# A change to a kernel

A Trainium2 kernel in Tile. Each change is traced through the code before it is run; then its result is given, and at the end why.

## The inputs

From the reference program:

~~~python
D_MODEL = 1024
BATCH = 1
SEQ = 512
DEPTH = 1
DEC_BATCH = 1
DEC_SEQ = 64
PAST_LEN = 128
CHUNK = 64
Q_BLOCK = 128
EPS = 1e-6
NEG = -1e30
D_MLSTM = D_MODEL
H_M = 4
DH_M = D_MLSTM // H_M
CONV_W = 4
H_A = 8
NOPE = 128
ROPE = 64
V_DIM = 128
Q_LORA = 384
KV_LORA = 256
D_ATT = H_A * V_DIM
ROPE_THETA = 10000.0
ATT_SCALE = (NOPE + ROPE) ** -0.5
SPLITS = (D_MLSTM, D_MLSTM, H_M, H_M, D_MLSTM, D_MLSTM, Q_LORA, KV_LORA, ROPE, D_ATT, D_MODEL, D_MODEL)
N_IN = D_MLSTM * 4 + H_M * 2 + Q_LORA + KV_LORA + ROPE + D_ATT + D_MODEL * 2
kernel_name = "mlstm_mla_gated_hybrid_stream_step"
_drawn_inputs = setup_inputs
def setup_inputs(seed: int = 0) -> dict:
    key = jax.random.key(seed)
    ks = jax.random.split(key, 32)
    f32 = jnp.float32
    def nrm(k, shape, scale):
        return jax.random.normal(k, shape, f32) * scale
    def gain(k, shape):
        return 1.0 + 0.02 * jax.random.normal(k, shape, f32)
    b_i = nrm(ks[0], (DEPTH, H_M), 0.1)
    b_f = jnp.linspace(3.0, 6.0, H_M, dtype=f32)[None, :] + nrm(ks[1], (DEPTH, H_M), 0.1)
    return {
        "x_prompt": nrm(ks[2], (BATCH, SEQ, D_MODEL), 1.0),
        "x_sample": nrm(ks[3], (DEC_BATCH, DEC_SEQ, D_MODEL), 1.0),
        "cache_ckv": nrm(ks[4], (DEPTH, DEC_BATCH, PAST_LEN, KV_LORA), 1.0),
        "cache_kr": nrm(ks[5], (DEPTH, DEC_BATCH, PAST_LEN, ROPE), 1.0),
        "state_conv": nrm(ks[6], (DEPTH, DEC_BATCH, CONV_W - 1, D_MLSTM), 1.0),
        "state_C": nrm(ks[7], (DEPTH, DEC_BATCH, H_M, DH_M, DH_M), 0.5),
        "state_n": nrm(ks[8], (DEPTH, DEC_BATCH, H_M, DH_M), 0.5),
        "state_m": nrm(ks[9], (DEPTH, DEC_BATCH, H_M), 1.0),
        "norm_g": gain(ks[10], (DEPTH, D_MODEL)),
        "w_in": nrm(ks[11], (DEPTH, D_MODEL, N_IN), D_MODEL ** -0.5),
        "b_if": jnp.concatenate([b_i, b_f], axis=-1),
        "conv_w": nrm(ks[12], (DEPTH, CONV_W, D_MLSTM), CONV_W ** -0.5),
        "conv_b": nrm(ks[13], (DEPTH, D_MLSTM), 0.02),
        "wq_m": nrm(ks[14], (DEPTH, H_M, DH_M, DH_M), DH_M ** -0.5),
        "wk_m": nrm(ks[15], (DEPTH, H_M, DH_M, DH_M), DH_M ** -0.5),
        "hnorm_g": gain(ks[16], (DEPTH, H_M, DH_M)),
        "qn_g": gain(ks[17], (DEPTH, Q_LORA)),
        "w_uq": nrm(ks[18], (DEPTH, Q_LORA, H_A * (NOPE + ROPE)), Q_LORA ** -0.5),
        "kvn_g": gain(ks[19], (DEPTH, KV_LORA)),
        "w_ukv": nrm(ks[20], (DEPTH, KV_LORA, H_A * (NOPE + V_DIM)), KV_LORA ** -0.5),
        "g_qn": gain(ks[21], (DEPTH, NOPE)),
        "g_qr": gain(ks[22], (DEPTH, ROPE)),
        "g_kn": gain(ks[23], (DEPTH, NOPE)),
        "g_kr": gain(ks[24], (DEPTH, ROPE)),
        "w_pm": nrm(ks[25], (DEPTH, D_MLSTM, D_MODEL), D_MLSTM ** -0.5),
        "w_pa": nrm(ks[26], (DEPTH, D_ATT, D_MODEL), D_ATT ** -0.5),
        "w_out": nrm(ks[27], (DEPTH, D_MODEL, D_MODEL), D_MODEL ** -0.5),
    }
def setup_inputs(seed=0):
    import zlib
    import numpy as np
    out = dict(_drawn_inputs(seed))
    spreads = {}
    factors = {'cache_kr': 3.616,
     'hnorm_g': 8.0,
     'qn_g': 8.0,
     'kvn_g': 2.88,
     'g_qn': 8.0,
     'g_qr': 8.0,
     'g_kn': 8.0}
    for name, (base, spread) in spreads.items():
        noise = np.random.default_rng([zlib.crc32(name.encode()), seed]).standard_normal(out[name].shape)
        drawn = base * np.exp(spread * noise) if base else spread * noise
        out[name] = __import__('jax').numpy.asarray(drawn.astype(out[name].dtype))
    for name, factor in factors.items():
        out[name] = (out[name] * factor).astype(out[name].dtype)
    return out
~~~

## The kernel

This version passes the check below. Parts that the changes do not touch are left out, as marked.

~~~python
from contextlib import ExitStack
import concourse.bass as bass
from concourse import mybir
from concourse._compat import with_exitstack
F32 = mybir.dt.float32
F32R = mybir.dt.float32r
BF16 = mybir.dt.bfloat16
AF = mybir.ActivationFunctionType
ALU = mybir.AluOpType
AX = mybir.AxisListType
P = 128
D = 1024
SEQ, DEC, PAST = 512, 64, 128
T = SEQ + DEC
TK = SEQ + PAST + DEC
H_M, DH = 4, 256
H_A, NOPE, ROPE, VD = 8, 128, 64, 128
QL, KL = 384, 256
QH = NOPE + ROPE
KB = D // P
EPS = 1e-6
NEG = -1e30
SCALE = float(QH) ** -0.5
HT = T // 2
START = "X0 A Q X1 C0 X2 B C1 S X3 X4 T0 L T1 T3 C3 C2 C4 T2 R T4 G0 W J"
PLAN = "K0 Z0 H0 K1 H1 Z1 M1 H2 H3 K2 Z2 M2 H4 H5 K3 Z3 M3 H6 H7"
N_SA = 3
RING = 5
O_X, O_V, O_I, O_O, O_Z = 0, 1024, 2048, 2056, 3080
O_CQ, O_KV, O_ZA, O_GM, O_GA = 4104, 4488, 4808, 5832, 6856
TILES = [(0, 128), (128, 128), (256, 128), (384, 128), (512, 64)]
KTILES = [(0, 128), (128, 128), (256, 128), (384, 128), (512, 128), (640, 64)]
@with_exitstack
def layer(ctx: ExitStack, tc, A, O):
    nc = tc.nc
    act, dve, pool, pe, sp = nc.scalar, nc.vector, nc.gpsimd, nc.tensor, nc.sync
    PSUM = bass.MemoryType.PSUM
    def mkpool(es, name, bufs=1, **kw):
        return es.enter_context(tc.tile_pool(name=name, bufs=bufs, reuse_waits="tile", **kw))
    pst = mkpool(ctx, "pst", space=PSUM)
    psa = mkpool(ctx, "psa", N_SA, space=PSUM)
    psk = mkpool(ctx, "psk", 5 - N_SA, space=PSUM)
    drm = mkpool(ctx, "drm", space=bass.MemoryType.DRAM)
    const = mkpool(ctx, "const")
    hpool = mkpool(ctx, "hT")
    gp = mkpool(ctx, "gates")
    rawp = mkpool(ctx, "raw")
    tt = mkpool(ctx, "tt")
    wr = rawp
    def SA():
        return psa.tile([P, 512], F32, tag="sa", name="sa")
    def SK():
        return psk.tile([P, 512], F32, tag="sk", name="sk")
    HALVES = (slice(0, HT), slice(HT, T))
    ident = const.tile([P, P], F32, name="ident")
    sp.dma_start(ident, A["ident"])
    mhalf = const.tile([P, 8], F32, name="mhalf")
    dve.memset(mhalf, -0.5)
    def rsqrt_of(dst, ms, n):
        pool.tensor_tensor(dst, ms, mhalf[0:n, 0:dst.shape[-1]], op=ALU.pow)
    negrow = const.tile([1, 64], BF16, name="negrow")
    dve.memset(negrow, NEG)
    indrow = const.tile([1, P], BF16, name="indrow")
    dve.memset(indrow, 0.0)
    dve.memset(indrow[:, 0:64], 1.0)
    cols = const.tile([P, 82], F32, name="cols")
    gqn_c = const.tile([P, 1], F32, name="gqn_c")
    gkn_c = cols[:, 81:82]
    def load_cols(wp):
        rows = wp.tile([82, P], F32, name="rows")
# ... lines 71 to 81 left out
    hhi = hpool.tile([P, KB, T], F32R, name="hhi")
    hlo = hpool.tile([P, KB, T], F32R, name="hlo")
    def split_of(hi, lo, src, eng=None):
        act.copy(hi, src)
        (eng or dve).tensor_tensor(lo, src, hi.bitcast(F32), op=ALU.subtract)
    def wload(src, nk, n, wp, hi_tag, lo_tag, width, bufs):
        raw = rawp.tile([P, 2 * D], F32, tag="raw", name="raw", bufs=2)[:, 0:nk * n].rearrange("p (k c) -> p k c", k=nk)
        sp.dma_start(raw, src.rearrange("(k p) c -> p k c", p=P))
        out = []
        kk = width // n
        for k0 in range(0, nk, kk):
            ks = min(kk, nk - k0)
            w = [wp.tile([P, width], F32R, tag=t, name=t, bufs=bufs)[:, 0:ks * n].rearrange("p (k c) -> p k c", k=ks)
                 for t in (hi_tag, lo_tag)]
            split_of(*w, raw[:, k0:k0 + ks])
            out.append(w)
        return out
    def gemm_f(ps, w, x, nk, c0=0):
        whi, wlo = w
        xhi, xlo = x
        trip = [(a, b, k) for a, b in ((whi, xhi), (whi, xlo), (wlo, xhi)) for k in range(nk)]
        for j, sl in enumerate(HALVES):
            for n, (a, b, k) in enumerate(trip):
                pe.matmul(ps[j], a[:, k, c0:c0 + P], b[:, k, sl], start=(n == 0), stop=(n == len(trip) - 1))
    def both(hs, ks):
        for i, x in enumerate((hhi, hlo)):
            pool.tensor_copy(hs[:, ks, i * DEC:(i + 1) * DEC], x[:, ks, SEQ:T].bitcast(F32))
    def gemm_s(out, ws, x, t0):
        trip = [(a[:, k], k0 + k) for k0, w in ws for a in w for k in range(a.shape[1])]
        for i, (a, k) in enumerate(trip):
            pe.matmul(out, x[:, k, t0:t0 + P], a, start=(i == 0), stop=(i == len(trip) - 1))
    def gemm_t(out, w, x, nk, t0, L, c0, n):
        whi, wlo = w
        xhi, xlo = x
        trip = [(a, b, k) for a, b in ((whi, xhi), (whi, xlo), (wlo, xhi)) for k in range(nk)]
        for i, (a, b, k) in enumerate(trip):
            pe.matmul(out, b[:, k, t0:t0 + L], a[:, k, c0:c0 + n],
                      start=(i == 0), stop=(i == len(trip) - 1))
    def fold(dst, ps):
        dve.tensor_copy(dst, ps[DEC:P])
        dve.tensor_tensor(dst, dst, ps[0:DEC], op=ALU.add)
    hx = (hhi, hlo)
    ring = ["b0", "b1", "b2"]
    KH = KB // 2
    def bank(tag):
        return pst.tile([P, 512], F32, tag=tag, name=tag)[:, 0:HT]
    def MM():
        out = []
        for _ in range(2):
            ring.append(ring.pop(0))
            out.append(bank(ring[-1]))
        return out
    def combos(f11, f12, f21, f22, dst, eng):
        eng.tensor_tensor(f11, f12, f11, op=ALU.subtract)
        split_of(*dst[0], f11)
        eng.tensor_tensor(f12, f22, f12, op=ALU.subtract)
        eng.tensor_tensor(f22, f22, f11, op=ALU.subtract)
        split_of(*dst[1], f22)
        split_of(*dst[2], f12)
        eng.tensor_tensor(f21, f21, f22, op=ALU.subtract)
        split_of(*dst[3], f21)
    def spair(wd, col, X, ct):
        raw = rawp.tile([P, 2 * D], F32, tag="raw", name="raw", bufs=2).rearrange("p (k c) -> p k c", k=KB)
        sp.dma_start(raw, wd[:, col:col + 2 * P].rearrange("(k p) c -> p k c", p=P))
        f11, f12, f21, f22 = (raw[:, k:k + KH, c:c + P] for c in (0, P) for k in (0, KH))
        def sw(f):
            w = [wr.tile([P, KH, P], F32R, tag=t, name=t, bufs=RING) for t in ("wh", "wl")]
            split_of(*w, f)
            return w
        tx, tz, ty = ring
        ring[:] = [ty, tz, tx]
        def prod(ps, a, b, first):
            trip = [(p, q, k) for p, q in ((0, 0), (0, 1), (1, 0)) for k in range(KH)]
            for n, (p, q, k) in enumerate(trip):
                pe.matmul(ps, a[p][:, k], X[b][q][:, k], start=(first and n == 0), stop=(n == len(trip) - 1), skip_group_check=True)
        a11 = sw(f11)
        pool.tensor_tensor(f11, f11, f21, op=ALU.subtract)
        pool.tensor_tensor(f21, f21, f22, op=ALU.add)
        px, pz = bank(tx), bank(tz)
        prod(px, a11, "B11", True)
        act.copy(ct[:, 0, 0:HT], px)
        s1 = sw(f21)
        pool.tensor_tensor(f21, f22, f11, op=ALU.subtract)
        prod(pz, s1, "T1", True)
        act.copy(ct[:, 1, HT:T], pz)
        s2 = sw(f21)
        prod(px, s2, "T2", False)
        act.copy(ct[:, 0, HT:T], px)
        a12 = sw(f12)
        pool.tensor_tensor(f12, f12, f21, op=ALU.subtract)
        py = bank(ty)
        prod(py, a12, "B21", True)
        dve.tensor_tensor(ct[:, 0, 0:HT], ct[:, 0, 0:HT], py, op=ALU.add)
        s3 = sw(f11)
        prod(px, s3, "T3", False)
        dve.tensor_tensor(ct[:, 1, HT:T], ct[:, 1, HT:T], px, op=ALU.add)
        s4 = sw(f12)
        prod(pz, s4, "B22", False)
        dve.tensor_tensor(ct[:, 0, HT:T], ct[:, 0, HT:T], pz, op=ALU.add)
        a22 = sw(f22)
        prod(px, a22, "T4", False)
        return px
    def tanh_pair(dst, ct, col):
        px = spair(A["w_in"], col, hq, ct)
        act.activation(dst[:, 0], ct[:, 0], AF.Tanh, scale=0.5)
        act.activation(dst[:, 1, HT:T], ct[:, 1, HT:T], AF.Tanh, scale=0.5)
        act.activation(dst[:, 1, 0:HT], px, AF.Tanh, scale=0.5)
        return px
    def gate_out(ct, col, scr, p):
        tanh_pair(ct, ct, col + 2 * p * P)
        sp.dma_start(scr[2 * p:2 * p + 2].rearrange("f p t -> p f t"), ct)
    hq = {n: (hhi[:, k:k + KH, s], hlo[:, k:k + KH, s]) for n, k, s in
          (("B11", 0, HALVES[0]), ("T3", 0, HALVES[1]), ("B21", KH, HALVES[0]), ("B22", KH, HALVES[1]))}
    for n in ("T1", "T2", "T4"):
        hq[n] = [tt.tile([P, KH, HT], F32R, name=n + i) for i in ("h", "l")]
    def operand(lp, tag, scr, q):
        for i in range(2):
            g = [lp.tile([P, 2, T], F32, tag=tag, name="g", bufs=2) for _ in range(2)]
            for u in range(2):
                f = 2 * i + 4 * u
                sp.dma_start(g[u], scr[f:f + 2].rearrange("f p t -> p f t"))
            s = slice(2 * i, 2 * i + 2)
            fs = [g[u][:, :, sl] for u in range(2) for sl in HALVES]
            for n, w in (("B11", 0), ("B21", 2), ("B22", 3)):
                split_of(q[n][0][:, s], q[n][1][:, s], fs[w])
            combos(*fs, [[x[:, s] for x in q[n]] for n in ("T1", "T2", "T3", "T4")], pool)
    def gated(lp, tag, ct, scr, wd, q, p):
        tg = lp.tile([P, 2, T], F32, tag=tag, name="tg", bufs=2)
        sp.dma_start(tg, scr[2 * p:2 * p + 2].rearrange("f p t -> p f t"))
        px = spair(wd, 2 * p * P, q, ct)
        dve.scalar_tensor_tensor(tg[:, 0], tg[:, 0], 1.0, ct[:, 0], ALU.add, ALU.mult)
        dve.scalar_tensor_tensor(tg[:, 1, HT:T], tg[:, 1, HT:T], 1.0, ct[:, 1, HT:T], ALU.add, ALU.mult)
        dve.scalar_tensor_tensor(tg[:, 1, 0:HT], tg[:, 1, 0:HT], 1.0, px, ALU.add, ALU.mult)
        return tg
    acol = gp.tile([P, 5, 4], F32, name="acol")
    wst = gp.tile([P, 5, 4], F32, name="wst")
    emc = gp.tile([P, 5, 4], F32, name="emc")
    decB = gp.tile([P, 5, 4], F32, name="decB")
    gT = gp.tile([P, 2, 5, 4], F32, name="gT")
    dve.memset(gT[64:P, 0, 4], NEG)
    dve.memset(gT[64:P, 1, 4], 100.0)
    gscr = drm.tile([2, 20, P], F32, name="gscr")
    gmscr = drm.tile([KB, P, T], F32, name="gmscr")
    gascr = drm.tile([KB, P, T], F32, name="pascr")
    hascr = drm.tile([KB, P, T], F32, name="hascr")
    hmscr = drm.tile([KB, P, T], F32, name="hmscr")
    mla_es = ctx.enter_context(ExitStack())
    mp = mkpool(mla_es, "mla", side="right")
    cqhi = mp.tile([P, 3, T + DEC], F32R, name="cqhi")
    cqlo = mp.tile([P, 3, SEQ], F32R, name="cqlo")
    ckhi = mp.tile([P, 2, TK + DEC], F32R, name="ckhi")
    cklo = mp.tile([P, 2, TK - DEC], F32R, name="cklo")
    krhi = mp.tile([P, TK], F32R, name="krhi")
    krlo = mp.tile([P, TK], F32R, name="krlo")
    cgq = mp.tile([P, 5, ROPE], F32, name="cgq")
    sgq = mp.tile([P, 5, ROPE], F32, name="sgq")
    with ExitStack() as es:
        s0 = mkpool(es, "start0", side="right")
        s1 = mkpool(es, "start", side="right")
        sw = mkpool(es, "startw", side="right")
        s2 = mkpool(es, "start2", side="right")
        nB = s0.tile([P, D], F32, tag="nB", name="nB", bufs=1)
        ones = s0.tile([P, P], F32, name="ones")
        dve.memset(ones, 1.0)
        small = {}
        for name, n in (("qn_g", QL), ("kvn_g", KL), ("g_kr", ROPE), ("g_qr", ROPE), ("b_if", 8)):
            small[name] = s0.tile([P, n], F32, name=name + "_b")
        wrm = s2.tile([P, P], BF16, name="wrm")
# ... lines 250 to 253 left out
        cos2 = s2.tile([P, 5, ROPE], F32, name="cos2")
        sin2 = s2.tile([P, 5, ROPE], F32, name="sin2")
        cgk = s2.tile([P, 5, ROPE], F32, name="cgk")
        sgk = s2.tile([P, 5, ROPE], F32, name="sgk")
        gq = s2.tile([P, ROPE], F32, name="gq")
        def load_small():
            for name in list(small)[1:]:
                sp.dma_start(small[name], A[name].rearrange("o d -> (o d)").partition_broadcast(P))
            for tb, src in ((cos2, A["cos2"]), (sin2, A["sin2"])):
                sp.dma_start(tb, src)
            pool.tensor_scalar(gq, small["g_qr"], SCALE, None, ALU.mult)
            for cg, sg, g in ((cgk, sgk, small["g_kr"]), (cgq, sgq, gq)):
                pool.tensor_tensor(cg, cos2, g.unsqueeze(1).broadcast_to([P, 5, ROPE]), op=ALU.mult)
                for a, b in ((0, 32), (32, 0)):
                    pool.tensor_tensor(sg[:, :, a:a + 32], sin2[:, :, a:a + 32],
                                       g[:, b:b + 32].unsqueeze(1).broadcast_to([P, 5, 32]), op=ALU.mult)
        NKV = KL + ROPE
        wB = [sw.tile([P, KB, NKV + 8], F32R, name=f"wB{i}") for i in range(2)]
        wA = [sw.tile([P, KB, QL], F32R, name=f"wA{i}") for i in range(2)]
        hs = s2.tile([P, KB, P], F32R, name="hs")
        rif = s2.tile([P, KB, 8], F32, name="rif")
        def load_a():
            for k0 in range(0, KB, 4):
                raw = rawp.tile([P, 2 * D], F32, tag="raw", name="raw", bufs=2)[:, 0:4 * QL].rearrange("p (k c) -> p k c", k=4)
                for k in (0, 2):
                    sp.dma_start(raw[:, k:k + 2], A["w_in"][(k0 + k) * P:(k0 + k + 2) * P, O_CQ:O_CQ + QL].rearrange("(k p) c -> p k c", p=P))
                    split_of(wA[0][:, k0 + k:k0 + k + 2], wA[1][:, k0 + k:k0 + k + 2], raw[:, k:k + 2])
        def load_b():
            sp.dma_start(rif, A["w_in"][:, O_I:O_I + 8].rearrange("(k p) c -> p k c", p=P))
            split_of(wB[0][:, :, NKV:], wB[1][:, :, NKV:], rif)
            for k0 in range(0, KB, 4):
                raw = rawp.tile([P, 2 * D], F32, tag="raw", name="raw", bufs=2)[:, 0:4 * NKV].rearrange("p (k c) -> p k c", k=4)
                for k in (0, 2):
                    sp.dma_start(raw[:, k:k + 2], A["w_in"][(k0 + k) * P:(k0 + k + 2) * P, O_KV:O_KV + NKV].rearrange("(k p) c -> p k c", p=P))
                    split_of(wB[0][:, k0 + k:k0 + k + 2, 0:NKV], wB[1][:, k0 + k:k0 + k + 2, 0:NKV], raw[:, k:k + 2])
        def xtile():
            return s1.tile([P, 2 * T], F32, tag="xt", name="xt", bufs=3)
        def h_combos():
            for k in range(KH):
                ks = slice(k, k + 1)
                ft = xtile().rearrange("p (f t) -> p f t", f=4)
                fs = [ft[:, i:i + 1] for i in range(4)]
                for f, n in zip(fs, ("B11", "T3", "B21", "B22")):
                    pool.tensor_tensor(f, hq[n][0][:, ks].bitcast(F32), hq[n][1][:, ks].bitcast(F32), op=ALU.add)
                combos(*fs, [[x[:, ks] for x in hq[n]] for n in ("T1", "T2", "T3", "T4")], pool)
        def gm_plain(i):
            ct = xtile().rearrange("p (f t) -> p f t", f=2)
            for f in range(2):
                w = wload(A["w_in"][:, O_GM + (2 * i + f) * P:O_GM + (2 * i + f + 1) * P], KB, P, wr, "wh", "wl", 512, RING)
                ps = MM()
                for j, sl in enumerate(HALVES):
                    trip = [(u, a, x, k) for u in range(2) for a, x in ((0, hhi), (0, hlo), (1, hhi)) for k in range(KH)]
                    for n, (u, a, x, k) in enumerate(trip):
                        pe.matmul(ps[j], w[u][a][:, k], x[:, u * KH + k, sl], start=(n == 0), stop=(n == len(trip) - 1))
                for j, sl in enumerate(HALVES):
                    act.activation(ct[:, f, sl], ps[j], AF.Tanh, scale=0.5)
            sp.dma_start(gmscr[2 * i:2 * i + 2].rearrange("f p t -> p f t"), ct)
        def rope_t(dst, xr, cg, sg, n, L, eng):
            t = s2.tile([P, ROPE], F32, tag="rt", name="rt", bufs=2)
            eng.tensor_tensor(t[0:L, 0:32], xr[0:L, 32:64], sg[0:L, n, 0:32], op=ALU.mult)
            eng.tensor_tensor(t[0:L, 32:64], xr[0:L, 0:32], sg[0:L, n, 32:64], op=ALU.mult)
            eng.tensor_tensor(dst, xr[0:L], cg[0:L, n], op=ALU.mult)
            eng.tensor_tensor(dst, dst, t[0:L], op=ALU.add)
        def x_tile(n):
            t0, L = TILES[n]
            xt = xtile()[:, 0:D]
            sp.dma_start(xt[0:L], A["x_prompt"][t0:t0 + L] if n < 4 else A["x_sample"])
            if n == 0:
                sp.dma_start(nB, A["norm_g"].rearrange("o d -> (o d)").partition_broadcast(P))
            st = s1.tile([P, 8], F32, tag="st", name="st", bufs=3)
            xs = s1.tile([P, D], F32, tag="xs", name="xs", bufs=1)
            act.activation(xs[0:L], xt[0:L], AF.Square, scale=D ** -0.5, accum_out=st[0:L, 0:1])
            dve.tensor_scalar(st[0:L, 1:2], st[0:L, 0:1], EPS, None, ALU.add)
            rsqrt_of(st[0:L, 2:3], st[0:L, 1:2], L)
            dve.scalar_tensor_tensor(xs[0:L], xt[0:L], st[0:L, 2:3], nB[0:L], ALU.mult, ALU.mult)
            for q in range(2):
                ps = SA()
                for k in range(4):
                    kk = 4 * q + k
                    pe.transpose(ps[:, k * P:k * P + L], xs[0:L, kk * P:(kk + 1) * P], ident[0:L, 0:L])
                pv = ps.rearrange("p (k t) -> p k t", k=4)[:, :, 0:L]
                qk = slice(4 * q, 4 * q + 4)
                split_of(hhi[:, qk, t0:t0 + L], hlo[:, qk, t0:t0 + L], pv)
                if n == 4:
                    both(hs, qk)
        def cq_tile(n):
# ... lines 340 to 342 left out
            cqn = s2.tile([P, QL], F32, tag="cqn", name="cqn", bufs=2)
# ... lines 344 to 349 left out
            sq = s2.tile([P, QL], F32, tag="sq", name="sq", bufs=1)
            s4 = s2.tile([P, 2], F32, tag="s4", name="s4", bufs=2)
# ... lines 352 to 360 left out
        def ck_tile(n):
# ... lines 362 to 365 left out
            else:
                gemm_s(ps[:, 0:NKV + 8], [(0, wB)], hs, 0)
                pn = s2.tile([P, QL], F32, tag="cqn", name="cqn", bufs=2)
# ... lines 369 to 371 left out
            sq = s2.tile([P, QL], F32, tag="sq", name="sq", bufs=1)
            s4 = s2.tile([P, 4], F32, tag="s5", name="s5", bufs=2)
# ... lines 374 to 377 left out
            ckn = s2.tile([P, KL], F32, tag="ckn", name="ckn", bufs=2)
            dve.scalar_tensor_tensor(ckn[0:L], ck, s4[0:L, 2:3], small["kvn_g"][0:L], ALU.mult, ALU.mult)
            krn = s2.tile([P, ROPE], F32, tag="krn", name="krn", bufs=2)
# ... lines 381 to 383 left out
            kro = s2.tile([P, 2, ROPE], F32, tag="kro", name="kro", bufs=2)
# ... lines 385 to 393 left out
        def latent(ckn, kro, kt0, L):
            ps = SA()
            for k in range(2):
                pe.transpose(ps[:, k * P:k * P + L], ckn[0:L, k * P:(k + 1) * P], ident[0:L, 0:L])
            pe.transpose(ps[:, 2 * P:2 * P + L], kro[0:L].rearrange("p a b -> p (a b)"), ident[0:L, 0:L])
            pv = ps.rearrange("p (k t) -> p k t", k=4)[:, 0:2, 0:L]
            split_of(ckhi[:, :, kt0:kt0 + L], cklo[:, :, kt0:kt0 + L] if L == P else ckhi[:, :, TK:], pv)
            split_of(krhi[:, kt0:kt0 + L], krlo[:, kt0:kt0 + L], ps[:, 2 * P:2 * P + L])
        def gates():
            gw = s0.tile([P, D], F32, tag="nB", name="gwork", bufs=1)
            g = gw[:, 7 * P:7 * P + 120].rearrange("p (a b) -> p a b", a=6)
            def gt(i):
                return g[:, i].rearrange("p (t h) -> p t h", t=5)
# ... lines 407 to 432 left out
            rw = gp.tile([1, 6, 20], F32, name="mrows")
# ... lines 434 to 467 left out
        def past():
            pk = s2.tile([P, KL], F32, tag="ckn", name="ckn", bufs=2)
            sp.dma_start(pk, A["cache_ckv"])
            pr = s2.tile([P, 2, ROPE], F32, tag="kro", name="kro", bufs=2)
            for a in range(2):
                sp.dma_start(pr[:, a], A["cache_kr"])
            latent(pk, pr, SEQ, PAST)
        def load_q():
            sp.dma_start(small["qn_g"], A["qn_g"].rearrange("o d -> (o d)").partition_broadcast(P))
        steps = {"Q": load_q, "X": x_tile, "A": load_a, "S": load_small, "B": load_b, "L": lambda: load_cols(s2), "C": cq_tile,
                 "T": ck_tile, "R": past, "J": gates, "W": h_combos, "G": gm_plain}
        for tok in START.split():
            steps[tok[0]](*(int(a) for a in tok[1:]))
    with ExitStack() as es:
        zp = mkpool(es, "zp", side="right")
        cw = mkpool(es, "cw", side="right")
        ap = mkpool(es, "att", side="right")
        ak = mkpool(es, "atk", side="right")
        aq = mkpool(es, "atq", side="right")
        def q_tile(wq, n, qT, qrT):
            t0, L = TILES[n]
            ps = SK()
            qs = ap.tile([P, 2, QH], F32, tag="qs", name="qs", bufs=2)
            pv = ps[:, 0:2 * QH].rearrange("p (h c) -> p h c", h=2)
            if n < 4:
                gemm_t(ps[:, 0:2 * QH], wq, (cqhi, cqlo), 3, t0, L, 0, 2 * QH)
                dve.tensor_copy(qs, pv)
            else:
                gemm_s(ps[:, 0:2 * QH], [(0, wq)], cqhi, t0)
                fold(qs[0:L], pv)
            r4 = ap.tile([P, 4], F32, tag="r4", name="r4", bufs=3)
            sq = ap.tile([P, NOPE], F32, tag="sq", name="sq", bufs=1)
            for hh in range(2):
                act.activation(sq[0:L], qs[0:L, hh, 0:NOPE], AF.Square, scale=NOPE ** -0.5, accum_out=r4[0:L, hh:hh + 1])
                act.activation(sq[0:L, 0:ROPE], qs[0:L, hh, NOPE:], AF.Square, scale=ROPE ** -0.5, accum_out=r4[0:L, 2 + hh:3 + hh])
            dve.tensor_scalar(r4[0:L], r4[0:L], EPS, None, ALU.add)
            rsqrt_of(r4[0:L], r4[0:L], L)
            qr = ap.tile([P, 2, ROPE], F32, tag="qr", name="qr", bufs=1)
            for hh in range(2):
                dve.tensor_scalar(qs[0:L, hh, NOPE:], qs[0:L, hh, NOPE:], r4[0:L, 2 + hh:3 + hh], None, ALU.mult)
                dve.tensor_scalar(qs[0:L, hh, 0:NOPE], qs[0:L, hh, 0:NOPE], r4[0:L, hh:hh + 1], None, ALU.mult)
            xr = qs[:, :, NOPE:]
            t = ap.tile([P, 2, ROPE], F32, tag="rt", name="rt", bufs=1)
            for a, b in ((0, 32), (32, 0)):
                pool.tensor_tensor(t[0:L, :, a:a + 32], xr[0:L, :, b:b + 32],
                                   sgq[0:L, n, a:a + 32].unsqueeze(1).broadcast_to([L, 2, 32]), op=ALU.mult)
            pool.tensor_tensor(qr[0:L], xr[0:L], cgq[0:L, n].unsqueeze(1).broadcast_to([L, 2, ROPE]), op=ALU.mult)
            pool.tensor_tensor(qr[0:L], qr[0:L], t[0:L], op=ALU.add)
            q2 = ap.tile([P, 2, 2, ROPE], F32R, tag="q2", name="q2", bufs=1)
            dve.tensor_copy(q2[0:L, :, 0], qr[0:L])
            dve.tensor_tensor(q2[0:L, :, 1], qr[0:L], q2[0:L, :, 0].bitcast(F32), op=ALU.subtract)
            yield
            ps2 = SK()
            for hh in range(2):
                pe.transpose(ps2[:, hh * P:hh * P + L], qs[0:L, hh, 0:NOPE], ident[0:L, 0:L])
                pe.transpose(ps2[:, (2 + hh) * P:(2 + hh) * P + L], q2[0:L, hh].rearrange("p s c -> p (s c)").bitcast(F32), ident[0:L, 0:L])
            for hh in range(2):
                act.activation(qT[hh][:, t0:t0 + L], ps2[:, hh * P:hh * P + L], AF.Copy, scale=gqn_c)
            dve.tensor_copy(qrT[:, :, t0:t0 + L], ps2.rearrange("p (k t) -> p k t", k=4)[:, 2:4, 0:L])
            yield
        def k_tile(wk, n, kT, v):
# ... lines 529 to 531 left out
            kn = ap.tile([P, 2, NOPE], F32, tag="kn", name="kn", bufs=2)
# ... lines 533 to 540 left out
            r2 = ap.tile([P, 2], F32, tag="r2", name="r2", bufs=3)
            sq = ap.tile([P, NOPE], F32, tag="sq", name="sq", bufs=1)
# ... lines 543 to 555 left out
        def soft(ps, L, n):
            pt = aq.tile([P, n], F32, tag=f"P{n}", name=f"P{n}", bufs=1)
            sc = ap.tile([P, 4], F32, tag="sc", name="sc", bufs=4)
            dve.tensor_reduce(sc[0:L, 0:1], ps, AX.X, ALU.max, negate=True)
            act.activation(pt[0:L, 0:n], ps, AF.Exp, bias=sc[0:L, 0:1], accum_out=sc[0:L, 1:2])
            dve.reciprocal(sc[0:L, 2:3], sc[0:L, 1:2])
            dve.tensor_scalar(pt[0:L, 0:n], pt[0:L, 0:n], sc[0:L, 2:3], 0.5, ALU.mult, ALU.mult)
            return pt
        def PT():
            return zp.tile([P, 2, T], F32, tag="ct", name="ct", bufs=2)
        def z_pair(p):
            ct = PT()
            px = spair(A["w_in"], O_ZA + 2 * p * P, hq, ct)
            for e, parts in ((0, ((ct[:, 0], slice(0, T)),)), (1, ((ct[:, 1, HT:T], HALVES[1]), (px, HALVES[0])))):
                th = zp.tile([P, T], F32, tag="th", name="th", bufs=1)
                for z, sl in parts:
                    act.activation(th[:, sl], z, AF.Tanh, scale=0.5)
                    dve.scalar_tensor_tensor(ct[:, e, sl], th[:, sl], 1.0, z, ALU.add, ALU.mult)
            return ct
        def head(h, hh, qT, qrT, kT, v, za):
# ... lines 576 to 590 left out
            pT = aq.tile([P, 10 * P], F32, tag="pT", name="pT", bufs=1)
# ... lines 592 to 604 left out
            pTs = aq.tile([P, nk], F32, tag=f"P{nk}", name="pTs", bufs=1)[:, 0:2 * DEC].rearrange("p (a t) -> p a t", a=2)
# ... lines 606 to 616 left out
        def kq(p):
            qT = [aq.tile([P, T], F32, tag="qT", name="qT", bufs=4) for _ in range(2)]
            qrT = aq.tile([P, 2, T], F32R, tag="qrT", name="qrT", bufs=2)
            kT = [ak.tile([P, TK], F32, tag="kT", name="kT", bufs=4) for _ in range(2)]
            v = ak.tile([P, 6, 2, VD], F32, tag="v", name="v", bufs=2)
# ... lines 622 to 646 left out
    NP = 3 + T + 3
    DV = DH + 2
    with ExitStack() as es:
        lp = mkpool(es, "mlstm", side="right")
        mask = lp.tile([P, P], F32, name="mask")
        pool.memset(mask, 0.0)
        pool.affine_select(mask, mask, pattern=[[1, P]], compare_op=ALU.is_ge, fill=NEG, base=0, channel_multiplier=-1)
        stash = lp.tile([P, 2, 3, KB], F32, name="stash")
        nstash = lp.tile([P, 2, H_M, 2], F32, name="nstash")
# ... lines 656 to 658 left out
        def PT():
            return lp.tile([P, 2, T], F32, tag="ct", name="ct", bufs=2)
        def conv_pair(h, uhi, ulo):
            ct = PT()
            px = spair(A["w_in"], O_X + 2 * h * P, hq, ct)
            for e in range(2):
                conv_block(2 * h + e, uhi, ulo, e, (px if e else ct[:, 0, 0:HT], ct[:, e, HT:T]))
        def conv_block(b, uhi, ulo, e, ps):
            xp = lp.tile([P, NP], F32, tag="xp", name="xp", bufs=1)
            dve.memset(xp[:, 0:3], 0.0)
            dve.tensor_copy(xp[:, SEQ + 3:SEQ + 6], cols[:, 0:24].rearrange("p (j b) -> p j b", b=8)[:, :, b])
            act.copy(xp[:, 3:3 + HT], ps[0])
            act.copy(xp[:, 3 + HT:3 + SEQ], ps[1][:, 0:SEQ - HT])
            act.copy(xp[:, 6 + SEQ:6 + T], ps[1][:, SEQ - HT:HT])
            dve.tensor_copy(stash[:, 0, :, b], xp[:, SEQ:SEQ + 3])
            dve.tensor_copy(stash[:, 1, :, b], xp[:, NP - 3:NP])
            W = NP - 3
            acc = lp.tile([P, W], F32, tag="acc", name="acc", bufs=2)
            dve.tensor_scalar(acc, xp[:, 0:W], cols[:, 32 + b:33 + b], cols[:, 64 + b:65 + b], ALU.mult, ALU.add)
            for j in range(1, 4):
                dve.scalar_tensor_tensor(acc, xp[:, j:j + W], cols[:, 32 + 8 * j + b:33 + 8 * j + b], acc, ALU.mult, ALU.add)
            th = lp.tile([P, W], F32, tag="th", name="th", bufs=1)
            act.activation(th, acc, AF.Tanh, scale=0.5)
            dve.scalar_tensor_tensor(acc, th, 1.0, acc, ALU.add, ALU.mult)
            for d0, s0, n in ((0, 0, SEQ), (SEQ, SEQ + 3, DEC)):
                split_of(uhi[:, e, d0:d0 + n], ulo[:, e, d0:d0 + n], acc[:, s0:s0 + n])
        def v_pair(h, va):
            ct = PT()
            px = spair(A["w_in"], O_V + 2 * h * P, hq, ct)
            act.copy(ct[:, 1, 0:HT], px)
# ... lines 689 to 698 left out
        def gate_pair(h, gate):
            tanh_pair(gate, PT(), O_O + 2 * h * P)
            tz = lp.tile([P, 2, T], F32, tag="tz", name="tz", bufs=2)
            ct = PT()
            px = tanh_pair(tz, ct, O_Z + 2 * h * P)
            dve.scalar_tensor_tensor(tz[:, 0], tz[:, 0], 1.0, ct[:, 0], ALU.add, ALU.mult)
            dve.scalar_tensor_tensor(tz[:, 1, HT:T], tz[:, 1, HT:T], 1.0, ct[:, 1, HT:T], ALU.add, ALU.mult)
            dve.scalar_tensor_tensor(tz[:, 1, 0:HT], tz[:, 1, 0:HT], 1.0, px, ALU.add, ALU.mult)
            dve.scalar_tensor_tensor(gate, gate, 1.0, tz, ALU.add, ALU.mult)
        def mhead(h):
            uhi = lp.tile([P, 2, T], F32R, tag="uhi", name="uhi", bufs=1)
            ulo = lp.tile([P, 2, T], F32R, tag="ulo", name="ulo", bufs=1)
            conv_pair(h, uhi, ulo)
            gate = lp.tile([P, 2, T], F32, tag="gate", name="gate", bufs=2)
            gate_pair(h, gate)
            hgB = lp.tile([P, DH], F32, tag="hgB", name="hgB", bufs=2)
            sp.dma_start(hgB, A["hnorm_g"][h].partition_broadcast(P))
            pool.tensor_scalar(hgB, hgB, 0.25, None, ALU.mult)
            va = [lp.tile([P, 5, DV], F32R, tag=f"va{i}", name=f"va{i}", bufs=1) for i in range(2)]
# ... lines 718 to 722 left out
            qf = lp.tile([P, 2, T], F32, tag="qf", name="qf", bufs=1)
            kf = lp.tile([P, 2, T], F32, tag="kf", name="kf", bufs=1)
# ... lines 725 to 731 left out
            E = lp.tile([P, 5, P], F32, tag="E", name="E", bufs=1)
            wi = lp.tile([P, 5, P], F32, tag="wi", name="wi", bufs=1)
# ... lines 734 to 738 left out
            tm = lp.tile([P, 2, T], F32, tag="tm", name="tm", bufs=2)
            Chl = [lp.tile([P, 2, DV], F32R, tag=f"C{i}", name=f"C{i}", bufs=1) for i in range(2)]
            C = {}
            def three(out, a, b, first, last):
                for i, (x, y) in enumerate(((a[0], b[0]), (a[0], b[1]), (a[1], b[0]))):
                    pe.matmul(out, x, y, start=(first and i == 0), stop=(last and i == 2))
            for c in (4, 0, 1, 2, 3):
# ... lines 746 to 748 left out
                if c in (0, 4):
                    C[s] = lp.tile([P, 2, DV], F32, tag="Cf", name="Cf", bufs=2)
# ... lines 751 to 760 left out
                SE = lp.tile([P, P], F32, tag="SE", name="SE", bufs=2)
                dve.tensor_tensor(SE[0:L, 0:L], ps[0:L, 0:L], E[0:L, c, 0:L], op=ALU.mult)
                SEs = [lp.tile([P, P], F32R, tag=f"SE{i}", name=f"SE{i}", bufs=2) for i in range(2)]
                split_of(SEs[0][0:L, 0:L], SEs[1][0:L, 0:L], SE[0:L, 0:L])
                if inter:
                    qi = lp.tile([P, 2, P], F32, tag="qi", name="qi", bufs=1)
                    pool.tensor_tensor(qi[:, :, 0:L], qf[:, :, t0:t0 + L],
                                       wi[:, c, 0:L].unsqueeze(1).broadcast_to([P, 2, L]), op=ALU.mult)
                    qis = [lp.tile([P, 2, P], F32R, tag=f"qi{i}", name=f"qi{i}", bufs=1) for i in range(2)]
# ... lines 770 to 773 left out
                kw = [lp.tile([P, DH], F32R, tag=f"kw{i}", name=f"kw{i}", bufs=2 - i) for i in range(2)]
# ... lines 775 to 789 left out
                sc = lp.tile([P, 8], F32, tag="sc", name="sc", bufs=3)
                hn = lp.tile([P, DH], F32, tag="hn", name="hn", bufs=2)
# ... lines 792 to 815 left out
        orow = lp.tile([48, P], F32, name="orow")
        nrow = lp.tile([16, P], F32, name="nrow")
# ... lines 818 to 822 left out
    with ExitStack() as es:
        lp = mkpool(es, "fin", side="right")
        hs = lp.tile([P, KB, P], F32R, name="hs")
        aq = {n: [lp.tile([P, KH, HT], F32R, name="a" + n + i) for i in ("h", "l")]
              for n in ("B11", "B21", "B22", "T1", "T2", "T3", "T4")}
        operand(lp, "g", hascr, aq)
        for p in range(KB // 2):
            ct = lp.tile([P, 2, T], F32, tag="ct", name="ct", bufs=2)
            ta = gated(lp, "gm", ct, gascr, A["w_pa"], aq, p)
            sp.dma_start(gascr[2 * p:2 * p + 2].rearrange("f p t -> p f t"), ta)
        operand(lp, "g", hmscr, hq)
        mhi, mlo = ([q[i] for q in (aq["B11"], aq["B21"], aq["B22"], aq["T1"])] for i in range(2))
        mt = [[x.rearrange("p k t -> p (k t)").rearrange("p (k t) -> p k t", k=2) for x in m] for m in (mhi, mlo)]
        for p in range(KB // 2):
            ta = lp.tile([P, 2, T], F32, tag="ga", name="ta", bufs=2)
            sp.dma_start(ta, gascr[2 * p:2 * p + 2].rearrange("f p t -> p f t"))
            ct = lp.tile([P, 2, T], F32, tag="ct", name="ct", bufs=2)
            tg = gated(lp, "gm", ct, gmscr, A["w_pm"], hq, p)
            dve.tensor_tensor(tg, tg, ta, op=ALU.add)
            split_of(mt[0][p], mt[1][p], tg)
            for i in range(2):
                pool.tensor_copy(hs[:, 2 * p:2 * p + 2, i * DEC:(i + 1) * DEC], mt[i][p][:, :, SEQ:T].bitcast(F32))
        NB = 256
        for nb in range(D // NB):
            cs = slice(nb * NB, (nb + 1) * NB)
            w = wload(A["w_out"][:, cs], KB, NB, wr, "wh", "wl", 512, RING)
            for n, (t0, L) in enumerate(TILES):
                xt = lp.tile([P, NB], F32, tag="xr", name="xr", bufs=3)
# ... lines 851 to 854 left out
                y = lp.tile([P, NB], F32, tag="y", name="y", bufs=3)
# ... lines 856 to 864 left out
_IN = {
# ... lines 866 to 872 left out
_OUT = [
# ... lines 874 to 881 left out
def kernel(**inputs):
# ... lines 883 to 888 left out
    def add(name, a):
        arrays["in_" + name] = a
        A[name] = nc.dram_tensor("in_" + name, a.shape, F32, kind="ExternalInput").ap()
# ... lines 892 to 902 left out
    for name, shape, _ in _OUT:
        O[name] = nc.dram_tensor("out_" + name, shape, F32, kind="ExternalOutput").ap()
# ... lines 905 to 909 left out
~~~

## The check

Each version is built for the chip and then run in the instruction-level simulator with its race detector on. The run must end, and the outputs must be finite and agree with the reference within bounds. A version can fail by a data race, a semaphore race, a deadlock, NaN or inf, wrong values, a read of memory that it has not written, or a refusal by the build. The simulator fills memory that was never written with NaN and refuses most reads of bytes that still belong to an earlier tile. Tile gives a tile its slot at its first write; tiles of one tag take their slots in the order in which the code first writes them, while other ready work may be reordered; a deadlock over slots is found when the kernel is built.

## Change 1, to the kernel above

~~~diff
--- before.py
+++ after.py
@@ -46,6 +46,7 @@
     gp = mkpool(ctx, "gates")
     rawp = mkpool(ctx, "raw")
     tt = mkpool(ctx, "tt")
+    ctp = mkpool(ctx, "ct")
     wr = rawp
     def SA():
         return psa.tile([P, 512], F32, tag="sa", name="sa")
@@ -123,6 +124,8 @@
     hx = (hhi, hlo)
     ring = ["b0", "b1", "b2"]
     KH = KB // 2
+    def PT():
+        return ctp.tile([P, 2, T], F32, tag="ct", name="ct", bufs=2)
     def bank(tag):
         return pst.tile([P, 512], F32, tag=tag, name=tag)[:, 0:HT]
     def MM():
@@ -227,19 +230,19 @@
     hmscr = drm.tile([KB, P, T], F32, name="hmscr")
     mla_es = ctx.enter_context(ExitStack())
     mp = mkpool(mla_es, "mla", side="right")
+    krhi = mp.tile([P, TK], F32R, name="krhi")
+    krlo = mp.tile([P, TK], F32R, name="krlo")
     cqhi = mp.tile([P, 3, T + DEC], F32R, name="cqhi")
     cqlo = mp.tile([P, 3, SEQ], F32R, name="cqlo")
     ckhi = mp.tile([P, 2, TK + DEC], F32R, name="ckhi")
     cklo = mp.tile([P, 2, TK - DEC], F32R, name="cklo")
-    krhi = mp.tile([P, TK], F32R, name="krhi")
-    krlo = mp.tile([P, TK], F32R, name="krlo")
     cgq = mp.tile([P, 5, ROPE], F32, name="cgq")
     sgq = mp.tile([P, 5, ROPE], F32, name="sgq")
     with ExitStack() as es:
+        sw = mkpool(es, "startw", side="right")
+        s1 = mkpool(es, "start", side="right")
+        s2 = mkpool(es, "start2", side="right")
         s0 = mkpool(es, "start0", side="right")
-        s1 = mkpool(es, "start", side="right")
-        sw = mkpool(es, "startw", side="right")
-        s2 = mkpool(es, "start2", side="right")
         nB = s0.tile([P, D], F32, tag="nB", name="nB", bufs=1)
         ones = s0.tile([P, P], F32, name="ones")
         dve.memset(ones, 1.0)
@@ -253,8 +256,7 @@
             pe.matmul(wps[:, 0:P], wrm, wrm, start=True, stop=True)
         cos2 = s2.tile([P, 5, ROPE], F32, name="cos2")
         sin2 = s2.tile([P, 5, ROPE], F32, name="sin2")
-        cgk = s2.tile([P, 5, ROPE], F32, name="cgk")
-        sgk = s2.tile([P, 5, ROPE], F32, name="sgk")
+        cgk, sgk = cos2, sin2
         gq = s2.tile([P, ROPE], F32, name="gq")
         def load_small():
             for name in list(small)[1:]:
@@ -262,7 +264,7 @@
             for tb, src in ((cos2, A["cos2"]), (sin2, A["sin2"])):
                 sp.dma_start(tb, src)
             pool.tensor_scalar(gq, small["g_qr"], SCALE, None, ALU.mult)
-            for cg, sg, g in ((cgk, sgk, small["g_kr"]), (cgq, sgq, gq)):
+            for cg, sg, g in ((cgq, sgq, gq), (cgk, sgk, small["g_kr"])):
                 pool.tensor_tensor(cg, cos2, g.unsqueeze(1).broadcast_to([P, 5, ROPE]), op=ALU.mult)
                 for a, b in ((0, 32), (32, 0)):
                     pool.tensor_tensor(sg[:, :, a:a + 32], sin2[:, :, a:a + 32],
@@ -270,7 +272,7 @@
         NKV = KL + ROPE
         wB = [sw.tile([P, KB, NKV + 8], F32R, name=f"wB{i}") for i in range(2)]
         wA = [sw.tile([P, KB, QL], F32R, name=f"wA{i}") for i in range(2)]
-        hs = s2.tile([P, KB, P], F32R, name="hs")
+        hs = ctp.tile([P, KB, P], F32R, tag="ct", name="hs", bufs=2)
         rif = s2.tile([P, KB, 8], F32, name="rif")
         def load_a():
             for k0 in range(0, KB, 4):
@@ -287,17 +289,17 @@
                     sp.dma_start(raw[:, k:k + 2], A["w_in"][(k0 + k) * P:(k0 + k + 2) * P, O_KV:O_KV + NKV].rearrange("(k p) c -> p k c", p=P))
                     split_of(wB[0][:, k0 + k:k0 + k + 2, 0:NKV], wB[1][:, k0 + k:k0 + k + 2, 0:NKV], raw[:, k:k + 2])
         def xtile():
-            return s1.tile([P, 2 * T], F32, tag="xt", name="xt", bufs=3)
+            return s1.tile([P, D], F32, tag="xt", name="xt", bufs=3)
         def h_combos():
             for k in range(KH):
                 ks = slice(k, k + 1)
-                ft = xtile().rearrange("p (f t) -> p f t", f=4)
+                ft = PT().rearrange("p a t -> p (a t)").rearrange("p (f t) -> p f t", f=4)
                 fs = [ft[:, i:i + 1] for i in range(4)]
                 for f, n in zip(fs, ("B11", "T3", "B21", "B22")):
                     pool.tensor_tensor(f, hq[n][0][:, ks].bitcast(F32), hq[n][1][:, ks].bitcast(F32), op=ALU.add)
                 combos(*fs, [[x[:, ks] for x in hq[n]] for n in ("T1", "T2", "T3", "T4")], pool)
         def gm_plain(i):
-            ct = xtile().rearrange("p (f t) -> p f t", f=2)
+            ct = PT()
             for f in range(2):
                 w = wload(A["w_in"][:, O_GM + (2 * i + f) * P:O_GM + (2 * i + f + 1) * P], KB, P, wr, "wh", "wl", 512, RING)
                 ps = MM()
@@ -316,13 +318,14 @@
             eng.tensor_tensor(dst, dst, t[0:L], op=ALU.add)
         def x_tile(n):
             t0, L = TILES[n]
-            xt = xtile()[:, 0:D]
+            xt = xtile()
             sp.dma_start(xt[0:L], A["x_prompt"][t0:t0 + L] if n < 4 else A["x_sample"])
             if n == 0:
                 sp.dma_start(nB, A["norm_g"].rearrange("o d -> (o d)").partition_broadcast(P))
             st = s1.tile([P, 8], F32, tag="st", name="st", bufs=3)
-            xs = s1.tile([P, D], F32, tag="xs", name="xs", bufs=1)
-            act.activation(xs[0:L], xt[0:L], AF.Square, scale=D ** -0.5, accum_out=st[0:L, 0:1])
+            xs = xt
+            xd = s1.tile([P, D], BF16, tag="xd", name="xd", bufs=1)
+            act.activation(xd[0:L], xt[0:L], AF.Square, scale=D ** -0.5, accum_out=st[0:L, 0:1])
             dve.tensor_scalar(st[0:L, 1:2], st[0:L, 0:1], EPS, None, ALU.add)
             rsqrt_of(st[0:L, 2:3], st[0:L, 1:2], L)
             dve.scalar_tensor_tensor(xs[0:L], xt[0:L], st[0:L, 2:3], nB[0:L], ALU.mult, ALU.mult)
@@ -479,10 +482,10 @@
         for tok in START.split():
             steps[tok[0]](*(int(a) for a in tok[1:]))
     with ExitStack() as es:
-        zp = mkpool(es, "zp", side="right")
         cw = mkpool(es, "cw", side="right")
         ap = mkpool(es, "att", side="right")
         ak = mkpool(es, "atk", side="right")
+        zp = mkpool(es, "zp", side="right")
         aq = mkpool(es, "atq", side="right")
         def q_tile(wq, n, qT, qrT):
             t0, L = TILES[n]
@@ -561,8 +564,6 @@
             dve.reciprocal(sc[0:L, 2:3], sc[0:L, 1:2])
             dve.tensor_scalar(pt[0:L, 0:n], pt[0:L, 0:n], sc[0:L, 2:3], 0.5, ALU.mult, ALU.mult)
             return pt
-        def PT():
-            return zp.tile([P, 2, T], F32, tag="ct", name="ct", bufs=2)
         def z_pair(p):
             ct = PT()
             px = spair(A["w_in"], O_ZA + 2 * p * P, hq, ct)
@@ -647,6 +648,9 @@
     NP = 3 + T + 3
     DV = DH + 2
     with ExitStack() as es:
+        lu = mkpool(es, "conv", side="right")
+        lg = mkpool(es, "gate", side="right")
+        lz = mkpool(es, "gatez", side="right")
         lp = mkpool(es, "mlstm", side="right")
         mask = lp.tile([P, P], F32, name="mask")
         pool.memset(mask, 0.0)
@@ -656,15 +660,13 @@
         Cp = O["C_p"].rearrange("(h e p) v -> h p e v", h=H_M, p=P)
         Cs = O["C_s"].rearrange("(h e p) v -> h p e v", h=H_M, p=P)
         Ci = A["state_C"].rearrange("(h e p) v -> h p e v", h=H_M, p=P)
-        def PT():
-            return lp.tile([P, 2, T], F32, tag="ct", name="ct", bufs=2)
         def conv_pair(h, uhi, ulo):
             ct = PT()
             px = spair(A["w_in"], O_X + 2 * h * P, hq, ct)
             for e in range(2):
                 conv_block(2 * h + e, uhi, ulo, e, (px if e else ct[:, 0, 0:HT], ct[:, e, HT:T]))
         def conv_block(b, uhi, ulo, e, ps):
-            xp = lp.tile([P, NP], F32, tag="xp", name="xp", bufs=1)
+            xp = lu.tile([P, NP], F32, tag="xp", name="xp", bufs=1)
             dve.memset(xp[:, 0:3], 0.0)
             dve.tensor_copy(xp[:, SEQ + 3:SEQ + 6], cols[:, 0:24].rearrange("p (j b) -> p j b", b=8)[:, :, b])
             act.copy(xp[:, 3:3 + HT], ps[0])
@@ -673,11 +675,11 @@
             dve.tensor_copy(stash[:, 0, :, b], xp[:, SEQ:SEQ + 3])
             dve.tensor_copy(stash[:, 1, :, b], xp[:, NP - 3:NP])
             W = NP - 3
-            acc = lp.tile([P, W], F32, tag="acc", name="acc", bufs=2)
+            acc = lu.tile([P, W], F32, tag="acc", name="acc", bufs=2)
             dve.tensor_scalar(acc, xp[:, 0:W], cols[:, 32 + b:33 + b], cols[:, 64 + b:65 + b], ALU.mult, ALU.add)
             for j in range(1, 4):
                 dve.scalar_tensor_tensor(acc, xp[:, j:j + W], cols[:, 32 + 8 * j + b:33 + 8 * j + b], acc, ALU.mult, ALU.add)
-            th = lp.tile([P, W], F32, tag="th", name="th", bufs=1)
+            th = lu.tile([P, W], F32, tag="th", name="th", bufs=1)
             act.activation(th, acc, AF.Tanh, scale=0.5)
             dve.scalar_tensor_tensor(acc, th, 1.0, acc, ALU.add, ALU.mult)
             for d0, s0, n in ((0, 0, SEQ), (SEQ, SEQ + 3, DEC)):
@@ -698,7 +700,7 @@
                 split_of(va[0][0:DEC, 4, es_], va[1][0:DEC, 4, es_], ps[0:DEC, 0:P])
         def gate_pair(h, gate):
             tanh_pair(gate, PT(), O_O + 2 * h * P)
-            tz = lp.tile([P, 2, T], F32, tag="tz", name="tz", bufs=2)
+            tz = lz.tile([P, 2, T], F32, tag="tz", name="tz", bufs=2)
             ct = PT()
             px = tanh_pair(tz, ct, O_Z + 2 * h * P)
             dve.scalar_tensor_tensor(tz[:, 0], tz[:, 0], 1.0, ct[:, 0], ALU.add, ALU.mult)
@@ -706,10 +708,10 @@
             dve.scalar_tensor_tensor(tz[:, 1, 0:HT], tz[:, 1, 0:HT], 1.0, px, ALU.add, ALU.mult)
             dve.scalar_tensor_tensor(gate, gate, 1.0, tz, ALU.add, ALU.mult)
         def mhead(h):
-            uhi = lp.tile([P, 2, T], F32R, tag="uhi", name="uhi", bufs=1)
-            ulo = lp.tile([P, 2, T], F32R, tag="ulo", name="ulo", bufs=1)
+            uhi = lu.tile([P, 2, T], F32R, tag="uhi", name="uhi", bufs=1)
+            ulo = lu.tile([P, 2, T], F32R, tag="ulo", name="ulo", bufs=1)
             conv_pair(h, uhi, ulo)
-            gate = lp.tile([P, 2, T], F32, tag="gate", name="gate", bufs=2)
+            gate = lg.tile([P, 2, T], F32, tag="gate", name="gate", bufs=2)
             gate_pair(h, gate)
             hgB = lp.tile([P, DH], F32, tag="hgB", name="hgB", bufs=2)
             sp.dma_start(hgB, A["hnorm_g"][h].partition_broadcast(P))
@@ -821,22 +823,25 @@
             sp.dma_start(O[cn].rearrange("j (b p) -> (j b) p", p=P), orow[24 * s:24 * s + 24])
             sp.dma_start(O[nn].rearrange("h (e p) -> (h e) p", p=P), nrow[8 * s:8 * s + 8])
     with ExitStack() as es:
+        f1 = mkpool(es, "fin1", side="right")
         lp = mkpool(es, "fin", side="right")
+        f2 = mkpool(es, "fin2", side="right")
         hs = lp.tile([P, KB, P], F32R, name="hs")
-        aq = {n: [lp.tile([P, KH, HT], F32R, name="a" + n + i) for i in ("h", "l")]
+        fp = {"B11": f1, "T1": f2, "T2": f2}
+        aq = {n: [fp.get(n, lp).tile([P, KH, HT], F32R, name="a" + n + i) for i in ("h", "l")]
               for n in ("B11", "B21", "B22", "T1", "T2", "T3", "T4")}
-        operand(lp, "g", hascr, aq)
+        operand(f1, "g", hascr, aq)
         for p in range(KB // 2):
-            ct = lp.tile([P, 2, T], F32, tag="ct", name="ct", bufs=2)
+            ct = PT()
             ta = gated(lp, "gm", ct, gascr, A["w_pa"], aq, p)
             sp.dma_start(gascr[2 * p:2 * p + 2].rearrange("f p t -> p f t"), ta)
-        operand(lp, "g", hmscr, hq)
+        operand(f1, "g", hmscr, hq)
         mhi, mlo = ([q[i] for q in (aq["B11"], aq["B21"], aq["B22"], aq["T1"])] for i in range(2))
         mt = [[x.rearrange("p k t -> p (k t)").rearrange("p (k t) -> p k t", k=2) for x in m] for m in (mhi, mlo)]
         for p in range(KB // 2):
             ta = lp.tile([P, 2, T], F32, tag="ga", name="ta", bufs=2)
             sp.dma_start(ta, gascr[2 * p:2 * p + 2].rearrange("f p t -> p f t"))
-            ct = lp.tile([P, 2, T], F32, tag="ct", name="ct", bufs=2)
+            ct = PT()
             tg = gated(lp, "gm", ct, gmscr, A["w_pm"], hq, p)
             dve.tensor_tensor(tg, tg, ta, op=ALU.add)
             split_of(mt[0][p], mt[1][p], tg)
~~~

### Trace

1. Hunks in order.
- A new left-side pool `ctp` and an outer `PT()`: tag "ct", shape [P,2,T], 2 bufs.
- `krhi`/`krlo` are created first in "mla".
- The start pools are reordered to startw, start, start2, start0.
- `cgk, sgk = cos2, sin2`, and the loop over tables now does `cgq` first.
- The start `hs` moves to `ctp`, tag "ct".
- `xtile` shrinks from 2*T to D columns; `h_combos` and `gm_plain` take `PT()` instead.
- `x_tile`: `xs = xt`, and the Square output goes to a BF16 `xd`.
- Attention: `zp` moves after `ak`, and the local `PT` goes.
- mLSTM: pools `lu`, `lg`, `lz` take xp/acc/th/uhi/ulo, gate and tz; the local `PT` goes.
- Final: pools `f1` and `f2`; the "g" tiles and `aB11` in `f1`, `aT1`/`aT2` in `f2`, `ct` from `PT()`.

2. Space. `ctp` costs 2 x 2 x 576 x 4 = 9216 bytes per partition for the whole kernel.
- Start phase: `hs` leaves (8 x 128 x 4 = 4096), `cgk`/`sgk` leave (2 x 5 x 64 x 4 = 2560), `xs` leaves (4096), three `xt` slots shrink by 512 each (1536), and `xd` adds 2048. Net: 9216 - 12288 + 2048 = -1024.
- Attention, mLSTM and final: each loses its own two-slot "ct" of 9216 bytes, so the net is zero.
- The other moves only change pool, with the same tags and bufs.

No phase grows, so a space refusal has no source here.

3. Names. `PT` is a local of `layer`, defined after `ctp` and before every call. `z_pair`, `conv_pair`, `gate_pair`, `h_combos` and `gm_plain` are closures over that same local. Before, the name was rebound per phase to a pool with the same shape and bufs. `lu`, `lg`, `lz`, `f1` and `f2` are assigned before the calls that use them. `spair` has its own local `s1` and `sw`, so the pool names do not leak in. `operand` takes its pool as a parameter, and `operand(f1, "g", ...)` passes one that is still open.

4. Does the shared "ct" tag hang in the start phase? `hs` is first written by `both(hs, qk)` in X4. START gives "X4 T0 L T1 T3 C3 C2 C4 T2 R T4 G0 W J". First writes of the tag are therefore hs (slot 0), G0's `ct` (slot 1), then four tiles in W.
- The printed reader of `hs` is `gemm_s(ps[:, 0:NKV + 8], [(0, wB)], hs, 0)`, in the decode branch of T4. `cq_tile` is partly left out; if C4 reads `hs`, it still precedes T4.
- W's first tile needs a free slot; slot 0 is free after those matmuls. Slot 1 is free after the DMA of G0 into `gmscr`. The second, third and fourth each take a slot that an earlier tile has freed.
- Nothing that T4 or G0 needs comes from W: `h_combos` writes only T1 to T4, which the printed `spair` calls read in later phases.

Every edge points backwards in code order, so the chain ends.

5. Are `hs` bytes correct in a slot of 4608 bytes? The tile is [P,8,128], 4096 bytes, and a tag is sized to its largest tile. `both` writes i=0 and i=1, 64 columns each, for `qk` 0:4 and 4:8: the whole of 8 x 128. All bytes read are written, and still by `pool.tensor_copy` into F32R.

6. `h_combos` with `PT().rearrange("p a t -> p (a t)").rearrange("p (f t) -> p f t", f=4)`: 1152 = 4 x 288, and HT = 288. Each `ft[:, i:i + 1]` is [P,1,288], matching `hq[n][0][:, ks]`. All four pieces are written by the adds before `combos`. In `gm_plain`, `ct[:, f, sl]` covers f = 0,1 and both halves before the DMA.

7. Does the aliasing of the rotary tables corrupt `cgq`? The new order runs `(cgq, sgq, gq)` first, reading untouched `cos2` and `sin2`. Then `(cgk, sgk, small["g_kr"])` writes `cos2 = cos2*g` elementwise in place. For (a,b) = (0,32), `sin2[:, :, 0:32]` is multiplied by `g[:, 32:64]`; for (32,0) the other half. No half is read after it has been overwritten. Had the old order stayed, `cgq` would carry g_kr too; the diff swaps it. The instructions read and write the same partitions, so the GpSimd warning about partitions written by another core does not touch them; Tile also supplies the dependencies. S precedes T0, the first printed consumer step.

8. `x_tile` with `xs = xt`. Square reads `xt` and writes `xd`, then `scalar_tensor_tensor(xs, xt, st, nB)` overwrites `xt` with itself scaled. Order: Square must read before the overwrite. That is a WAR which Tile tracks, and the overwrite also needs `st[:, 2:3]`, which derives from Square's `accum_out`. In-place at equal addresses with two SBUF tensor inputs has no two-port mode, by the Trainium skill's VectorE page, and every input starts at partition 0. The transposes then read normalised `xs[0:L]`, all 1024 columns written. For n = 4, L = 64 throughout.

9. Is the BF16 `xd` a low-precision accumulation? Only the elementwise output is BF16; `accum_out=st[0:L, 0:1]` stays F32. The Trainium skill's activation-table page says the accumulator adds the fp32 results and works with bf16 or fp32 operands. If a model rounded each square first, relative errors near 1e-3 would average over 1024 terms to some 5e-5, halved by the root. The builder's own test is not shown; the accumulating destination gives it nothing narrow. `xd` is SBUF, so the PSUM narrow-write rule is not involved, and nothing reads it.

10. `xt` slots now live until the transposes. X3 reuses X0's slot, so its SP load waits on X0's eight transposes. Those need `ident`, `nB` and the SA banks, whose loads and copies all precede X3 in code. Nothing waits on a later SP DMA, so no cycle forms.

11. "ct" in later phases. Z0's tile waits for W's tiles, which finish without attention. `gate_pair` takes two tiles per head: the first is dead after `tanh_pair(gate, PT(), ...)`, the second after the tz updates. That is the count of the earlier two-slot pool. `head`, `mhead`, `v_pair` and the PLAN dispatch are partly left out; their `PT` calls, whatever they are, meet the same two slots as before. Crossing phases only adds waits on earlier tiles.

12. Final phase. `mt` uses B11, B21, B22 and T1, now in `f1`, `lp` and `f2`. Each is its own tile and is viewed by itself (4 x 288 = 2 x 576), so nothing assumes adjacency. `f1`, `lp` and `f2` close together in reverse order. The right-side pools of the other phases also open and close as a stack, with `mla_es` opened below the start and attention pools.

13. Weighing. The riskiest new access is `hs` inside the rotating "ct" tag; it closes because T4 comes before G0 and W in START and first writes follow that order. Next is the in-place `cos2`/`sin2`, closed by the swapped loop tuple. Then comes the BF16 Square output, closed by the F32 `st`. No fault is found on the printed lines, so the forecast is a pass, with remaining doubt over the left-out lines and builder checks.

Verdict before the run: it passes the check (chance of passing: 87 in 100).

### Result

The version passed the check.

## Why change 1 passed

A near version was refused by the build:

~~~text
ValueError: Not enough space for pool "start2" with 18.875 kb per partition, max_allocated=0 in MemoryType.SB. There was 17.96875 kb per partition left
  Pool allocated at kernel.py:39
  line 911, in kernel: layer(tc, A, O)
~~~

From that version to this one:

~~~diff
--- before.py
+++ after.py
@@ -257,6 +257,5 @@
         cos2 = s2.tile([P, 5, ROPE], F32, name="cos2")
         sin2 = s2.tile([P, 5, ROPE], F32, name="sin2")
-        cgk = s2.tile([P, 5, ROPE], F32, name="cgk")
-        sgk = s2.tile([P, 5, ROPE], F32, name="sgk")
+        cgk, sgk = cos2, sin2
         gq = s2.tile([P, ROPE], F32, name="gq")
         def load_small():
@@ -266,5 +265,5 @@
                 sp.dma_start(tb, src)
             pool.tensor_scalar(gq, small["g_qr"], SCALE, None, ALU.mult)
-            for cg, sg, g in ((cgk, sgk, small["g_kr"]), (cgq, sgq, gq)):
+            for cg, sg, g in ((cgq, sgq, gq), (cgk, sgk, small["g_kr"])):
                 pool.tensor_tensor(cg, cos2, g.unsqueeze(1).broadcast_to([P, 5, ROPE]), op=ALU.mult)
                 for a, b in ((0, 32), (32, 0)):
@@ -274,5 +273,5 @@
         wB = [sw.tile([P, KB, NKV + 8], F32R, name=f"wB{i}") for i in range(2)]
         wA = [sw.tile([P, KB, QL], F32R, name=f"wA{i}") for i in range(2)]
-        hs = s2.tile([P, KB, P], F32R, name="hs")
+        hs = ctp.tile([P, KB, P], F32R, tag="ct", name="hs", bufs=2)
         rif = s2.tile([P, KB, 8], F32, name="rif")
         def load_a():
@@ -291,9 +290,9 @@
                     split_of(wB[0][:, k0 + k:k0 + k + 2, 0:NKV], wB[1][:, k0 + k:k0 + k + 2, 0:NKV], raw[:, k:k + 2])
         def xtile():
-            return s1.tile([P, 2 * T], F32, tag="xt", name="xt", bufs=3)
+            return s1.tile([P, D], F32, tag="xt", name="xt", bufs=3)
         def h_combos():
             for k in range(KH):
                 ks = slice(k, k + 1)
-                ft = xtile().rearrange("p (f t) -> p f t", f=4)
+                ft = PT().rearrange("p a t -> p (a t)").rearrange("p (f t) -> p f t", f=4)
                 fs = [ft[:, i:i + 1] for i in range(4)]
                 for f, n in zip(fs, ("B11", "T3", "B21", "B22")):
@@ -301,5 +300,5 @@
                 combos(*fs, [[x[:, ks] for x in hq[n]] for n in ("T1", "T2", "T3", "T4")], pool)
         def gm_plain(i):
-            ct = xtile().rearrange("p (f t) -> p f t", f=2)
+            ct = PT()
             for f in range(2):
                 w = wload(A["w_in"][:, O_GM + (2 * i + f) * P:O_GM + (2 * i + f + 1) * P], KB, P, wr, "wh", "wl", 512, RING)
@@ -320,11 +319,12 @@
         def x_tile(n):
             t0, L = TILES[n]
-            xt = xtile()[:, 0:D]
+            xt = xtile()
             sp.dma_start(xt[0:L], A["x_prompt"][t0:t0 + L] if n < 4 else A["x_sample"])
             if n == 0:
                 sp.dma_start(nB, A["norm_g"].rearrange("o d -> (o d)").partition_broadcast(P))
             st = s1.tile([P, 8], F32, tag="st", name="st", bufs=3)
-            xs = s1.tile([P, D], F32, tag="xs", name="xs", bufs=1)
-            act.activation(xs[0:L], xt[0:L], AF.Square, scale=D ** -0.5, accum_out=st[0:L, 0:1])
+            xs = xt
+            xd = s1.tile([P, D], BF16, tag="xd", name="xd", bufs=1)
+            act.activation(xd[0:L], xt[0:L], AF.Square, scale=D ** -0.5, accum_out=st[0:L, 0:1])
             dve.tensor_scalar(st[0:L, 1:2], st[0:L, 0:1], EPS, None, ALU.add)
             rsqrt_of(st[0:L, 2:3], st[0:L, 1:2], L)
~~~

Space in the start phase decides it; the rule comes from the message. The shared `ctp` adds 2 x 4608 = 9216 bytes throughout, while the start phase, unlike the later ones, had no "ct" of its own to give up.

The near version keeps `cgk`/`sgk` tiles, `hs` in `s2`, wide `xt` and a full F32 `xs`. Its "start2" sums to 19328 bytes, the message's 18.875 kb, with 17.96875 kb left: short by 928 bytes. "start0", created after it, needs another 7712, so the whole phase was short by 8640 bytes.

The differing lines free 10240 bytes: 2560 by `cgk, sgk = cos2, sin2`, 4096 by `hs = ctp.tile(...)`, 1536 by the D-wide `xt`, 2048 by `xs = xt` with a BF16 `xd`. By that count 1600 bytes remain.

The savings needed cover. The swapped tuple derives `cgq`/`sgq` before `cos2`/`sin2` are overwritten. `h_combos` and `gm_plain`, which need 2*T columns, move to `PT()`. START puts T4, whose printed `gemm_s` reads `hs`, before G0 and W, so the rotation of "ct" ends.

On a chip. No chip run of this version is shown, and a pass in the simulator leaves that open.

The trace in hindsight. The forecast was right. Step 2 decided it: -12288 + 2048 + 9216 = -1024 recounts correctly, and the near message agrees, since 1600 bytes left here means 576 in the earlier kernel. Step 13 leaves space out of its ranking, although the near version failed there.

The pass settles, for the simulator, the builder doubt of step 9 over the BF16 Square output, and the slot order of steps 4 and 11. Step 4 on `cq_tile`, and step 11 on `head`, `mhead`, `v_pair` and the PLAN dispatch, rested partly on left-out lines.

To carry over. When a per-phase buffer becomes a pool that lives for the whole kernel, add up the bytes of the phase that had no such buffer, and check that each tile reused or overwritten to pay for it has had its last other read.
